# A change to a kernel

A Trainium2 kernel in Tile for eight cores. Each change is traced through the code before it is run; then its result is given, and at the end why.

## The inputs

From the reference program:

~~~python
D_MODEL = 1024
BATCH = 1
SEQ = 512
DEPTH = 1
HEAD_DIM = 64
D_MIX = D_MODEL
D_MIX_A = D_MIX // 2
D_MIX_B = D_MIX - D_MIX_A
N_HEADS_A = D_MIX_A // HEAD_DIM
DIFF_QK_DIM = HEAD_DIM // 2
N_HEADS_B = D_MIX_B // HEAD_DIM
GQA_GROUP = 4
N_KV_B = N_HEADS_B // GQA_GROUP
D_FF = ((8 * D_MODEL // 3 + 127) // 128) * 128
GRID_W = 64
ROPE_THETA = 10000.0
ROPE_AXIS_DIM = HEAD_DIM // 2
N_BUCKETS = 32
MAX_DISTANCE = 128
Q_BLOCK = 128
EPS = 1e-6
COLS_QA = N_HEADS_A * 2 * DIFF_QK_DIM
COLS_KA = N_HEADS_A * 2 * DIFF_QK_DIM
COLS_VA = N_HEADS_A * HEAD_DIM
COLS_QB = N_HEADS_B * HEAD_DIM
COLS_KB = N_KV_B * HEAD_DIM
COLS_VB = N_KV_B * HEAD_DIM
D_IN_PROJ = COLS_QA + COLS_KA + COLS_VA + COLS_QB + COLS_KB + COLS_VB
kernel_name = "hybrid_diffattn_gqa_axialrope_macaron"
_first_inputs = setup_float32
_narrow_inputs = setup_float32
~~~

The reference program's inputs, by name, type and shape, before any split over the cores:

~~~text
x: bfloat16 [1, 512, 1024]
ffn1_norm: bfloat16 [1, 1024]
ffn1_w_gate: bfloat16 [1, 1024, 2816]
ffn1_w_up: bfloat16 [1, 1024, 2816]
ffn1_w_down: bfloat16 [1, 2816, 1024]
mix_norm: bfloat16 [1, 1024]
w_in: bfloat16 [1, 1024, 2304]
lambda_q1: bfloat16 [1, 32]
lambda_k1: bfloat16 [1, 32]
lambda_q2: bfloat16 [1, 32]
lambda_k2: bfloat16 [1, 32]
diff_subln: bfloat16 [1, 64]
q_norm: bfloat16 [1, 64]
k_norm: bfloat16 [1, 64]
rel_bias: bfloat16 [32, 8]
w_out: bfloat16 [1, 1024, 1024]
ffn2_norm: bfloat16 [1, 1024]
ffn2_w_gate: bfloat16 [1, 1024, 2816]
ffn2_w_up: bfloat16 [1, 1024, 2816]
ffn2_w_down: bfloat16 [1, 2816, 1024]
final_norm: bfloat16 [1024]
~~~

## The kernel

This version passes the check below.

~~~python
import math
from contextlib import ExitStack
import numpy as np
import ml_dtypes
import concourse.bass as bass
from concourse import mybir
F32 = mybir.dt.float32
BF = mybir.dt.bfloat16
HF = mybir.dt.float16
AF = mybir.ActivationFunctionType
OP = mybir.AluOpType
AX = mybir.AxisListType
EPS = 1e-6
def input_shard_spec():
    return {
        "x": (None, "core_a", None),
        "ffn1_w_gate": (None, None, ("core_b", "hbm")),
        "ffn1_w_up": (None, None, ("core_b", "hbm")),
        "ffn1_w_down": (None, ("core_b", "hbm"), None),
        "ffn2_w_gate": (None, None, ("core_b", "hbm")),
        "ffn2_w_up": (None, None, ("core_b", "hbm")),
        "ffn2_w_down": (None, ("core_b", "hbm"), None),
        "rel_bias": (None, ("core_a", "core_b", "hbm")),
    }
def _consts():
    bf, hf = ml_dtypes.bfloat16, np.float16
    c = {}
    ident = np.eye(128)
    blk = np.zeros((128, 128))
    blk[:64, :64] = 1
    blk[64:, 64:] = 1
    sel2 = np.zeros((128, 4, 128))
    for R in range(8):
        for q in range(16):
            for h in range(4):
                sel2[R * 16 + q, h, (R // 4) * 64 + q * 4 + h] = 1
    c["cb"] = np.concatenate([blk, ident[::-1]], axis=1).astype(bf)
    c["cs"] = sel2.reshape(128, 512).astype(bf)
    rot = np.zeros((128, 128))
    for i in range(0, 128, 2):
        rot[i + 1, i] = -1.0
        rot[i, i + 1] = 1.0
    pos = np.arange(512)
    inv = 10000.0 ** (-np.arange(0, 32, 2, dtype=np.float32) / 32)
    ang = np.concatenate([(pos // 64)[:, None] * inv, (pos % 64)[:, None] * inv], axis=1)
    ang = np.repeat(ang, 2, axis=1).T
    sel1 = np.zeros((128, 32))
    for R in range(8):
        for q in range(16):
            sel1[R * 16 + q, (R // 4) * 16 + q] = 1
    c["csel"] = sel1.astype(hf)
    c["cf"] = np.concatenate([rot, np.concatenate([np.cos(ang)] * 2), np.concatenate([np.sin(ang)] * 2)], axis=1).astype(hf)
    rel = 511 - np.arange(1024)
    n = np.abs(rel)
    nf = np.maximum(n, 1).astype(np.float32)
    large = 8 + (np.log(nf / np.float32(8)) / np.float32(math.log(16)) * np.float32(8)).astype(np.int32)
    large = np.minimum(large, 15)
    bk = np.where(rel > 0, 16, 0) + np.where(n < 8, n, large)
    c["coh"] = (bk[None, :] == np.arange(32)[:, None]).astype(bf)
    c["cpair"] = np.kron(np.eye(32), np.ones((4, 4))).astype(np.float32)
    return c
def kernel(tc, ins, outs):
    with tc.manual_schedule():
        _body(tc, ins, outs)
ORDER = """
pB x1g6 qk x1g4 x1g3 kz0 kz1 pV x1g1 qr x1g5 sqB t1 S00 vT S30 S01 M00 pssB x1g0 TP30 rB M01 x1g2 S21 x1g7 prot M30
pvt E00 S10 t2 TP21 DA30 vb TP31 M10 E01 TA30 t3 S20 E10 M21 S11 TA01 XA30 TA00 qkB DA21 TP20 M20 XA00 S31 XA01 kBT
TA21 DA20 M11 TA10 XA21 SB0 M31 TA20 E11 SB1 MB0 SB2 DA31 XA20 TQ0 TA11 MB1 DB0 XA10 SB3 TA31 MB2 XA11 AA2 DB1 AA0
XA31 MB3 TB0 DB2 AA1 O10 O12 AA3 EB0 RA0 DB3 RA2 TQ1 CA0 CA2 O13 TB1 OA0 O11 OA2 AB0 TQ2 RA1 EB1 QA2 TB2 CA1 RB0 rS2
OA1 TQ3 OB0 RA3 EB2 TB3 QA1 CA3 AB1 QA0 Y0 OA3 EB3 rS0 Y1 rS1 QA3 RB1 AB2 rA1 rS3 AB3 Y3 RB2 rA3 nA0 Y2 RB3 OB1 nA1
OT0 OB2 nA2 OB3 OT1 nA3 OX0 OX1 OT3 OT2 OX3 OX2
"""
def _body(tc, ins, outs):
    nc = tc.nc
    out = outs[0]
    V, A, T, G, SP = nc.vector, nc.scalar, nc.tensor, nc.gpsimd, nc.sync
    cst = _consts()
    with ExitStack() as es:
        wp = es.enter_context(tc.sbuf_pool(name="wp", bufs=1))
        sb = es.enter_context(tc.sbuf_pool(name="sb", bufs=1))
        wk = es.enter_context(tc.sbuf_pool(name="wk", bufs=4))
        ps = es.enter_context(tc.psum_pool(name="ps", bufs=1))
        def bank(shape, dtype=F32, name="bank"):
            return ps.tile(shape, dtype, tag="bank", bufs=6, name=name)
        def aux(shape, dtype=F32, name="aux"):
            return ps.tile(shape, dtype, tag="aux", bufs=2, name=name)
        def sync_dep(inst, on):
            tc.add_manual_dep(inst.ins, on.ins.name,
                              mybir.DependencyInfo(mybir.DependencyClass.Sync, mybir.DependencyReason.DATA), reason="pace")
        def const(name, dt, eng, after=None):
            arr = cst[name]
            d = nc.inline_tensor(arr, name=name)
            tl = sb.tile(list(arr.shape), dt, name=name)
            i = eng.dma_start(out=tl[:], in_=d[:])
            if after is not None:
                sync_dep(i, after)
            return tl
        A.preload_act_table_set("natural_log_exp_and_others")
        wz = sb.tile([128, 512], BF, name="wz")
        V.memset(wz[:], 0.0)
        grow = sb.tile([24, 128], BF, name="grow")
        G.dma_start(out=grow[0:8, :], in_=ins["ffn1_norm"][0].rearrange("(c p) -> c p", p=128))
        ident = sb.tile([128, 128], BF, name="ident")
        G.memset(ident[:], 0.0)
        G.affine_select(out=ident[:], in_=ident[:], compare_op=OP.not_equal, fill=1.0, base=0,
                        pattern=[[-1, 128]], channel_multiplier=1)
        rb = sb.tile([32, 1], BF, name="rb")
        G.dma_start(out=rb[:], in_=ins["rel_bias"][:, :])
        coh = const("coh", BF, G)
        G.dma_start(out=grow[8:16, :], in_=ins["mix_norm"][0].rearrange("(c p) -> c p", p=128))
        G.dma_start(out=grow[16:24, :], in_=ins["ffn2_norm"][0].rearrange("(c p) -> c p", p=128))
        xt = [sb.tile([128, 1024], BF, name=f"x{t}") for t in range(2)]
        SP.dma_start(out=xt[0][:], in_=ins["x"][0, 0:128, :])
        SP.dma_start(out=xt[1][:], in_=ins["x"][0, 128:256, :])
        wgu1 = wp.tile([128, 8, 1408], BF, name="wgu1", tag="wgu")
        def load_gu(dst, wg, wu, groups, first=None):
            for lo, hi in groups:
                r = slice(lo * 128, hi * 128)
                q = [SP.dma_start(out=dst[:, lo:hi, 0:704], in_=wg[0, r, :].rearrange("(c p) f -> p c f", p=128)),
                     SP.dma_start(out=dst[:, lo:hi, 768:1408], in_=wu[0, r, 0:640].rearrange("(c p) f -> p c f", p=128))]
                if hi == 8:
                    q.append(SP.dma_start(out=dst[:, :, 704:768], in_=wu[0, :, 640:704].rearrange("(c p) f -> p c f", p=128)))
                if first is not None:
                    for i in q:
                        sync_dep(i, first)
        def load_d(dst, wd):
            SP.dma_start(out=dst[:, 0:5, :], in_=wd[0, 0:640, :].rearrange("(b p) d -> p b d", p=128))
            SP.dma_start(out=dst[64:128, 5, :], in_=wd[0, 640:704, :])
        load_gu(wgu1, ins["ffn1_w_gate"], ins["ffn1_w_up"], ((0, 1), (1, 2), (2, 4), (4, 6), (6, 8)))
        ones = sb.tile([128, 128], BF, name="ones")
        G.memset(ones[:], 1.0)
        wd1 = wp.tile([128, 6, 1024], BF, name="wd1")
        G.memset(wd1[0:64, 5, :], 0.0)
        load_d(wd1, ins["ffn1_w_down"])
        sel1 = const("csel", HF, SP)[:]
        pid = SP.partition_id()
        kvo = SP.snap((pid // 4) * 64)
        ho = SP.snap(pid * 64)
        wi = wp.tile([128, 8, 384], BF, name="wi")
        w_in = ins["w_in"][0]
        for k, off in enumerate([ho, 512 + ho, 1536 + ho, 2048 + kvo, 1024 + ho, 2176 + kvo]):
            SP.dma_start(out=wi[:, :, k * 64:(k + 1) * 64],
                         in_=w_in[:, bass.ds(off, 64)].rearrange("(c p) f -> p c f", p=128))
        epst = sb.tile([128, 2], F32, name="epst")
        G.memset(epst[:, 0:1], EPS)
        G.memset(epst[:, 1:2], EPS / 16)
        ones32 = sb.tile([128, 128], F32, name="ones32")
        G.memset(ones32[:], 1.0)
        e0 = sb.tile([128, 1], F32, name="e0")
        G.memset(e0[:], 1.0 / 128)
        gsf = sb.tile([128, 1], F32, name="gsf")
        G.memset(gsf[64:128], 1.0)
        wd2 = wp.tile([128, 6, 1024], BF, name="wd2")
        G.memset(wd2[0:64, 5, :], 0.0)
        hT = sb.tile([128, 6, 256], HF, name="hT")
        G.memset(hT[0:64, 5, :], 0.0)
        h2 = sb.tile([128, 6, 256], BF, name="h2")
        G.memset(h2[0:64, 5, :], 0.0)
        lamv = sb.tile([128, 4, 32], BF, name="lamv")
        for k, nm in enumerate(["lambda_q1", "lambda_k1", "lambda_q2", "lambda_k2"]):
            G.dma_start(out=lamv[:, k, :], in_=ins[nm][0:1, :].broadcast_to([128, 32]))
        gqk = sb.tile([128, 1], BF, name="gqk")
        G.dma_start(out=gqk[0:64], in_=ins["q_norm"][0].rearrange("(p o) -> p o", o=1))
        G.dma_start(out=gqk[64:128], in_=ins["k_norm"][0].rearrange("(p o) -> p o", o=1))
        gsl = sb.tile([128, 1], BF, name="gsl")
        G.dma_start(out=gsl[0:64], in_=ins["diff_subln"][0].rearrange("(p o) -> p o", o=1))
        gf = sb.tile([128, 256], BF, name="gf")
        cb = const("cb", BF, SP)
        blk, flip = cb[:, 0:128], cb[:, 128:256]
        cf = const("cf", HF, SP)
        rot, cos, sin = cf[:, 0:128], cf[:, 128:640], cf[:, 640:1152]
        kz = [sb.tile([128, 512], HF, name=f"kz{m}") for m in range(3)]
        for m in range(3):
            G.memset(kz[m][:], 0.0)
        x2z = sb.tile([128, 8, 2, 32, 4], BF, name="x2z")
        G.memset(x2z[:], 0.0)
        vb = sb.tile([128, 4, 2, 65], BF, name="vb")
        G.memset(vb[:], 1.0)
        gqf = sb.tile([128, 1], F32, name="gqf")
        G.tensor_scalar(out=gqf[0:64], in0=gqk[0:64], scalar1=0.125, scalar2=None, op0=OP.mult)
        G.tensor_scalar(out=gqf[64:128], in0=gqk[64:128], scalar1=1.0, scalar2=None, op0=OP.mult)
        G.tensor_scalar(out=gsf[0:64], in0=gsl[0:64], scalar1=0.8, scalar2=None, op0=OP.mult)
        rotg = sb.tile([128, 128], HF, name="rotg")
        cosg = sb.tile([128, 512], HF, name="cosg")
        def lnexp(outt, ss, scale, eps=0):
            A.activation(out=outt, in_=ss, func=AF.Ln, bias=epst[0:ss.shape[0], eps:eps + 1], scale=scale)
            A.activation(out=outt, in_=outt, func=AF.Exp, scale=-0.5)
        def warm(n, name):
            pw = bank([128, 512], name=name)
            for _ in range(n):
                T.matmul(pw[:], lhsT=wz[:, 0:128], rhs=wz[:], start=True, stop=True, skip_group_check=True)
        warm(6, "pw0")
        ss0 = sb.tile([128, 2], F32, name="ss0")
        junk = sb.tile([128, 1024], BF, name="junk", tag="junk0")
        junkv = sb.tile([128, 1024], BF, name="junkv", tag="junk1")
        A.activation(out=junk[:], in_=xt[0][:], func=AF.Square, accum_out=ss0[:, 0:1])
        xnT = sb.tile([128, 8, 256], HF, name="xnT")
        gT = sb.tile([128, 3, 8], F32, name="gT")
        pT = [bank([128, 4, 256], BF, name=f"pT{k}") for k in range(2)]
        for c in range(8):
            T.transpose(pT[c // 4][:, c % 4, 0:128], xt[0][:, c * 128:(c + 1) * 128], ident[:])
        pg = aux([128, 8], BF, name="pg")
        T.transpose(pg[:], grow[0:8, :], ident[0:8, 0:8])
        g1f = sb.tile([128, 8], F32, name="g1f")
        V.tensor_scalar(out=g1f[:], in0=pg[:], scalar1=1.0 / 16, scalar2=None, op0=OP.mult)
        for c in range(8):
            T.transpose(pT[c // 4][:, c % 4, 128:256], xt[1][:, c * 128:(c + 1) * 128], ident[:])
        for c in range(8):
            if c >= 4:
                A.activation(out=xnT[:, c, :], in_=pT[c // 4][:, c % 4, :], func=AF.Copy, scale=g1f[:, c:c + 1])
            else:
                V.tensor_scalar(out=xnT[:, c, :], in0=pT[c // 4][:, c % 4, :], scalar1=g1f[:, c:c + 1], scalar2=None, op0=OP.mult)
        V.tensor_tensor_reduce(out=junkv[:], in0=xt[1][:], in1=xt[1][:], scale=1.0, scalar=0.0,
                               op0=OP.mult, op1=OP.add, accum_out=ss0[:, 1:2])
        r0 = sb.tile([128, 2], F32, name="r0")
        lnexp(r0[:], ss0[:], 1.0 / 1024)
        A.preload_act_table_set("silu_and_others")
        r16 = sb.tile([128, 2], F32, name="r16")
        V.tensor_scalar(out=r16[:], in0=r0[:], scalar1=16.0, scalar2=None, op0=OP.mult)
        dg = sb.tile([128, 2, 128], F32, name="dg")
        for t in range(2):
            V.tensor_scalar(out=dg[:, t, :], in0=ident[:], scalar1=r16[:, t:t + 1], scalar2=None, op0=OP.mult)
        r128 = sb.tile([128, 2], F32, name="r128")
        V.tensor_scalar(out=r128[:], in0=r0[:], scalar1=128.0, scalar2=None, op0=OP.mult)
        def gu(acc, w, rhs, b, c):
            o = acc[b][:] if b < 5 else acc[b][:]
            if b < 5:
                T.matmul(o[:, 0:256], lhsT=w[:, c, b * 128:(b + 1) * 128], rhs=rhs(c),
                         start=(c == 0), stop=(c == 7), skip_group_check=True)
                return T.matmul(o[:, 256:512], lhsT=w[:, c, 768 + b * 128:896 + b * 128], rhs=rhs(c),
                         start=False, stop=(c == 7), skip_group_check=True)
            else:
                T.matmul(o[:, 0:256], lhsT=w[:, c, 640:768], rhs=rhs(c),
                         start=(c == 0), stop=(c == 7), skip_group_check=True)
        def finish(acc, b, rbt, ht, hs):
            lo = 0 if b < 5 else 64
            n = 128 if b < 5 else 64
            tg = wk.tile([128, 256], F32, name="tg", tag="e0")
            V.tensor_tensor(out=tg[lo:128], in0=acc[b][0:n, 0:256], in1=rbt[0:n, :], op=OP.mult)
            s = wk.tile([128, 256], F32, name="sg", tag="e1")
            A.activation(out=s[lo:128], in_=tg[lo:128], func=AF.Silu)
            def second():
                u = acc[b][:, 256:512] if b < 5 else acc[b][64:128, 0:256]
                V.scalar_tensor_tensor(out=ht[lo:128, b, :], in0=s[lo:128], scalar=hs, in1=u, op0=OP.mult, op1=OP.mult)
            return second
        def swiglu(w, rhs, rbt, ht, hs, KO, M, mid, post=None):
            acc = [bank([128, 512], name=f"acc{b}") for b in range(6)]
            for c in range(KO):
                for b in range(5):
                    i = gu(acc, w, rhs, b, c)
                if c == M - 1:
                    mid()
            if post is not None:
                post(i)
            prev = None
            for b in range(6):
                for c in range(KO if b < 5 else 0, 8):
                    gu(acc, w, rhs, b, c)
                nxt = finish(acc, b, rbt, ht, hs)
                if prev is not None:
                    prev()
                prev = nxt
            prev()
        rb1 = sb.tile([128, 256], F32, name="rb1")
        gmx = sb.tile([128, 8, 1], F32, name="gmx")
        bvec = sb.tile([1, 1024], BF, name="bvec")
        bdram = nc.dram_tensor("bias_vec", [1024], BF)
        bw = sb.tile([128, 896], BF, name="bw")
        def mid1():
            pg = aux([128, 24], BF, name="pg")
            T.transpose(pg[:], grow[:], ident[0:24, 0:24])
            V.tensor_copy(out=gT[:].rearrange("p k c -> p (k c)"), in_=pg[:])
            V.tensor_scalar(out=gmx[:, :, 0], in0=gT[:, 1, :], scalar1=1.0 / 16, scalar2=None, op0=OP.mult)
            prb = aux([128, 256], name="prb")
            for t in range(2):
                T.matmul(prb[:, t * 128:(t + 1) * 128], lhsT=ones32[:], rhs=dg[:, t, :], start=True, stop=True, skip_group_check=True)
            V.tensor_copy(out=rb1[:], in_=prb[:])
            bias_vec()
        def bias_vec():
            pbs = [aux([1, 512], name="pb") for k in range(2)]
            for k in range(2):
                T.matmul(pbs[k][:], lhsT=rb[:], rhs=coh[:, k * 512:(k + 1) * 512], start=True, stop=True)
                A.activation(out=bvec[:, k * 512:(k + 1) * 512], in_=pbs[k][:], func=AF.Copy)
            SP.dma_start(out=bdram[:].rearrange("(o f) -> o f", o=1), in_=bvec[:])
            SP.dma_start(out=bw[:], in_=bass.AP(bdram, 0, [[1, 128], [1, 896]]))
        swiglu(wgu1, lambda c: xnT[:, c, :], rb1, hT, 0.25, 6, 3, mid1)
        A.preload_act_table_set("natural_log_exp_and_others")
        part1 = [[sb.tile([128, 512], HF, name=f"part1_{t}{d}", tag=f"part{t}{d}") for d in range(2)] for t in range(2)]
        rc1 = [[sb.tile([128, 512], HF, name=f"rc1_{t}{d}") for d in range(2)] for t in range(2)]
        hall = [[sb.tile([128, 8, 128], HF, name=f"hall{t}{k}") for k in range(2)] for t in range(2)]
        rall = [sb.tile([128, 8, 32], HF, name=f"rall{t}") for t in range(2)]
        oall = sb.tile([128, 8, 64], BF, name="oall")
        xall = [sb.tile([128, 8, 128], BF, name=f"xall{k}") for k in range(2)]
        rall2 = sb.tile([128, 8, 32], F32, name="rall2")
        part2 = [[sb.tile([128, 512], BF, name=f"part2_{t}{d}", tag=f"part{t}{d}") for d in range(2)] for t in range(2)]
        rc2 = [[sb.tile([128, 512], BF, name=f"rc2_{t}{d}") for d in range(2)] for t in range(2)]
        fall = [sb.tile([128, 8, 256], BF, name=f"fall{k}") for k in range(2)]
        flat = [rc1[t][d] for t in range(2) for d in range(2)] + hall[0] + hall[1] + rall + [oall] + xall + [rall2] + \
               [rc2[t][d] for t in range(2) for d in range(2)] + fall
        cc = es.enter_context(tc.collective(replica_groups=[list(range(8))], shared_outs=[x[:] for x in flat], sems=len(flat)))
        sem_of = {id(x): s for x, s in zip(flat, cc.sems)}
        def send(dst, src, **pat):
            s = sem_of[id(dst)]
            n = cc.remote_dma_broadcast_einops(dst[:], src, remote_sem=s, **pat)
            cc.wait_inc(s, n, acquire=[dst[:]])
        x1p = [bank([128, 8, 2, 16], name=f"x1p{t}") for t in range(2)]
        x1v = [x1p[t][:].rearrange("p c a q -> p c (a q)") for t in range(2)]
        hnT = sb.tile([128, 2, 8, 32], HF, name="hnT")
        sq1 = sb.tile([128, 2, 8, 32], BF, name="sq1")
        x1s = sb.tile([128, 8, 64], F32, name="x1s")
        r1 = sb.tile([128, 2, 32], HF, name="r1")
        r1f = sb.tile([128, 2, 32], F32, name="r1f")
        rnat = sb.tile([128, 512], HF, name="rnat")
        bt = sb.tile([128, 896], F32, name="bt")
        gate = []
        def down1(t, d, bs, pd):
            for b in bs:
                T.matmul(pd[:], lhsT=hT[:, b, t * 128:(t + 1) * 128], rhs=wd1[:, b, d * 512:(d + 1) * 512],
                         start=(b == 0), stop=(b == 5))
        def share1(t, d, pd):
            V.scalar_tensor_tensor(out=part1[t][d][:], in0=pd[:], scalar=r128[:, t:t + 1],
                                   in1=xt[t][:, d * 512:(d + 1) * 512], op0=OP.mult, op1=OP.add)
            send(rc1[t][d], part1[t][d][:], rearrange="R (S q) f -> S (R q) f")
        def gather_x1(t):
            for c in range(8):
                T.matmul(x1p[t][:, c, :, :], lhsT=rc1[t][c // 4][:, (c % 4) * 128:(c % 4 + 1) * 128], rhs=sel1, start=True, stop=True, skip_group_check=True)
            for k in range(2):
                ck = slice(4 * k, 4 * k + 4)
                V.tensor_tensor(out=hnT[:, t, ck], in0=x1v[t][:, ck], in1=gmx[:, ck].broadcast_to([128, 4, 32]), op=OP.mult)
                send(hall[t][k], hnT[:, t, ck].rearrange("p c f -> p (c f)"), repeat="R p f -> S p R f")
            A.activation(out=sq1[:, t], in_=x1v[t], func=AF.Square, scale=1.0 / 16)
        def norm_x1(t):
            pss = aux([128, 32], name="pss1")
            for c in range(8):
                gate.append(T.matmul(pss[:], lhsT=ones, rhs=sq1[:, t, c, :], start=(c == 0), stop=(c == 7)))
            A.activation(out=r1f[:, t], in_=pss[:], func=AF.Ln, bias=epst[:, 1:2], scale=1.0 / 1024)
            A.activation(out=r1[:, t], in_=r1f[:, t], func=AF.Exp, scale=-0.5)
            send(rall[t], r1[:, t], repeat="R p f -> S p R f")
            for a in range(2):
                A.activation(out=x1s[:, :, (2 * a + t) * 16:(2 * a + t + 1) * 16], in_=x1v[t][:, :, a * 16:(a + 1) * 16], func=AF.Copy, scale=0.25)
        def nat_r(t):
            for a in range(2):
                V.tensor_copy(out=rnat[:, (2 * a + t) * 128:(2 * a + t + 1) * 128].rearrange("p (r i) -> p r i", r=8),
                              in_=rall[t][:].rearrange("p r (a i) -> p a r i", a=2)[:, a])
        def proj(p, k, t):
            po = p[:].rearrange("p (a t r i) -> p t a r i", a=2, t=2, r=8)[:, t]
            for c in range(8):
                T.matmul(po, lhsT=wi[:, c, k * 128:(k + 1) * 128],
                         rhs=hall[t][c // 4][:].rearrange("p r (c a i) -> p c a r i", a=2, i=16)[:, c % 4],
                         start=(c == 0), stop=(c == 7), skip_group_check=True)
        for t, d in ((0, 0), (0, 1), (1, 0)):
            pd = bank([128, 512], name="pd1")
            down1(t, d, range(6), pd)
            share1(t, d, pd)
        for h in range(2):
            hs = slice(512 + h * 256, 768 + h * 256)
            pd = bank([128, 256], name="pd1h")
            for b in range(6):
                T.matmul(pd[:], lhsT=hT[:, b, 128:256], rhs=wd1[:, b, hs], start=(b == 0), stop=(b == 5))
            V.scalar_tensor_tensor(out=part1[1][1][:, h * 256:(h + 1) * 256], in0=pd[:], scalar=r128[:, 1:2],
                                   in1=xt[1][:, hs], op0=OP.mult, op1=OP.add)
            if h == 0:
                gather_x1(0)
        send(rc1[1][1], part1[1][1][:], rearrange="R (S q) f -> S (R q) f")
        norm_x1(0)
        lsum = sb.tile([128, 2], F32, name="lsum")
        ljunk = sb.tile([128, 32], F32, name="ljunk")
        for k in range(2):
            V.tensor_tensor_reduce(out=ljunk[:], in0=lamv[:, 2 * k, :], in1=lamv[:, 2 * k + 1, :], scale=1.0, scalar=0.0,
                                   op0=OP.mult, op1=OP.add, accum_out=lsum[:, k:k + 1])
        lexp = sb.tile([128, 2], F32, name="lexp")
        A.activation(out=lexp[:], in_=lsum[:], func=AF.Exp)
        nlam = sb.tile([128, 1], F32, name="nlam")
        V.tensor_tensor(out=nlam[:], in0=lexp[:, 1:2], in1=lexp[:, 0:1], op=OP.subtract)
        V.tensor_scalar(out=nlam[:], in0=nlam[:], scalar1=-0.2, scalar2=None, op0=OP.add)
        G.tensor_scalar(out=rotg[:], in0=rot, scalar1=gqf[:], scalar2=None, op0=OP.mult)
        G.tensor_scalar(out=cosg[:], in0=cos, scalar1=gqf[:], scalar2=None, op0=OP.mult)
        warm(2, "pw1")
        pA = bank([128, 512], name="pA")
        pV = bank([128, 512], name="pV")
        pB = bank([128, 512], name="pB")
        proj(pA, 0, 0)
        gather_x1(1)
        proj(pB, 1, 0)
        norm_x1(1)
        nat_r(0)
        for lo, hi in ((0, 4), (4, 7)):
            pb = aux([128, 512], name="pbt")
            for j in range(lo, hi):
                T.matmul(pb[:, (j - lo) * 128:(j - lo + 1) * 128], lhsT=bw[:, 768 - 128 * j:896 - 128 * j], rhs=flip,
                         start=True, stop=True, skip_group_check=True)
            A.activation(out=bt[:, lo * 128:hi * 128], in_=pb[:, 0:(hi - lo) * 128], func=AF.Copy)
        proj(pV, 2, 0)
        nat_r(1)
        proj(pA, 0, 1)
        wo = wp.tile([128, 8, 1024], BF, name="wo")
        for lo in (0, 64):
            i = SP.dma_start(out=wo[lo:lo + 64], in_=ins["w_out"][0, lo * 8:lo * 8 + 512, :].rearrange("(r p) d -> p r d", p=64))
            sync_dep(i, gate[-1])
        wgu2 = wp.tile([128, 8, 1408], BF, name="wgu2", tag="wgu")
        load_gu(wgu2, ins["ffn2_w_gate"], ins["ffn2_w_up"], ((0, 2), (2, 4), (4, 6), (6, 8)), gate[-1])
        sync_dep(SP.dma_start(out=wd2[:, 0:2, :], in_=ins["ffn2_w_down"][0, 0:256, :].rearrange("(b p) d -> p b d", p=128)), gate[-1])
        sync_dep(SP.dma_start(out=wd2[:, 2:4, :], in_=ins["ffn2_w_down"][0, 256:512, :].rearrange("(b p) d -> p b d", p=128)), gate[-1])
        x1g = sb.tile([128, 8, 64], F32, name="x1g")
        qk = sb.tile([128, 512], HF, name="qk")
        qr = sb.tile([128, 512], HF, name="qr")
        sqB = sb.tile([128, 512], BF, name="sqB")
        vT = sb.tile([128, 512], BF, name="vT")
        rB = sb.tile([128, 512], HF, name="rB")
        rBf = sb.tile([128, 512], F32, name="rBf", tag="junk0")
        t1 = sb.tile([128, 512], HF, name="t1")
        t2 = sb.tile([128, 512], HF, name="t2")
        t3 = sb.tile([128, 512], HF, name="t3")
        qkB = sb.tile([128, 512], HF, name="qkB")
        rz = sb.tile([128, 4, 3], F32, name="rz")
        c2 = sb.tile([128, 4], F32, name="c2")
        nm = sb.tile([128, 4, 3], F32, name="nm")
        oA = sb.tile([128, 4, 64], F32, name="oA")
        o1 = sb.tile([128, 4, 65], F32, name="o1")
        ez = sb.tile([128, 4], F32, name="ez")
        junkm = sb.tile([128, 512], BF, name="junkm", tag="junk1")
        osb = sb.tile([128, 4, 128], BF, name="osb")
        osend = sb.tile([128, 8, 4, 16], BF, name="osend")
        sqA = sb.tile([128, 64], BF, name="sqA")
        ssA = sb.tile([128, 4], F32, name="ssA")
        rA = sb.tile([128, 4], F32, name="rA")
        st = {}
        ops = {}
        def op(name, eng, dur, deps, alloc=(), free=()):
            def deco(f):
                ops[name] = f
                return f
            return deco
        @op("pB", "PE", 1.05, [])
        def _():
            proj(pB, 1, 1)
        @op("pV", "PE", 1.05, ["pB"])
        def _():
            proj(pV, 2, 1)
        @op("vT", "V", 0.6, ["pV"], free=("bank",))
        def _():
            V.tensor_tensor(out=vT[:], in0=pV[:], in1=rnat[:], op=OP.mult)
        @op("pvt", "PE", 0.25, ["vT"], alloc=("aux",))
        def _():
            st["pvt"] = aux([128, 4, 128], BF, name="pvt")
            for g in range(4):
                T.transpose(st["pvt"][:, g, :], vT[:, g * 128:(g + 1) * 128], ident[:])
        @op("vb", "A", 0.5, ["pvt"], free=("aux",))
        def _():
            A.activation(out=vb[:, :, :, 0:64], in_=st["pvt"][:].rearrange("p g (h v) -> p g h v", h=2), func=AF.Copy)
        @op("qk", "V", 0.6, [], free=("bank",))
        def _():
            V.scalar_tensor_tensor(out=qk[:], in0=pA[:], scalar=32 ** -0.25, in1=rnat[:], op0=OP.mult, op1=OP.mult)
        @op("kz0", "V", 0.2, ["qk"])
        def _():
            V.tensor_copy(out=kz[0][0:32, :], in_=qk[64:96, :])
        @op("kz1", "A", 0.52, ["qk"])
        def _():
            A.activation(out=kz[1][32:64, :], in_=qk[96:128, :], func=AF.Copy)
        @op("qr", "V", 0.6, ["pB"], free=("bank",))
        def _():
            V.tensor_tensor(out=qr[:], in0=pB[:], in1=rnat[:], op=OP.mult)
        @op("sqB", "A", 0.52, ["qr"])
        def _():
            A.activation(out=sqB[:], in_=qr[:], func=AF.Square)
        @op("t1", "G", 1.1, ["qr"])
        def _():
            G.tensor_tensor(out=t1[:], in0=qr[:], in1=cosg[:], op=OP.mult)
        @op("prot", "PE", 0.27, ["qr"], alloc=("bank",))
        def _():
            st["prot"] = bank([128, 512], name="prot")
            T.matmul(st["prot"][:], lhsT=rotg[:], rhs=qr[:], start=True, stop=True)
        @op("t2", "V", 0.6, ["prot"], free=("bank",))
        def _():
            V.tensor_tensor(out=t2[:], in0=st["prot"][:], in1=sin, op=OP.mult)
        @op("t3", "V", 0.335, ["t1", "t2"])
        def _():
            V.tensor_tensor(out=t3[:], in0=t1[:], in1=t2[:], op=OP.add)
        @op("pssB", "PE", 0.27, ["sqB"], alloc=("bank",))
        def _():
            st["pssB"] = bank([128, 512], name="pssB")
            T.matmul(st["pssB"][:], lhsT=blk, rhs=sqB[:], start=True, stop=True)
        @op("rB", "A", 1.1, ["pssB"], free=("bank",))
        def _():
            A.activation(out=rBf[:], in_=st["pssB"][:], func=AF.Ln, bias=epst[:, 0:1], scale=1.0 / 64)
            A.activation(out=rB[:], in_=rBf[:], func=AF.Exp, scale=-0.5)
        @op("qkB", "V", 0.335, ["t3", "rB"])
        def _():
            V.tensor_tensor(out=qkB[:], in0=t3[:], in1=rB[:], op=OP.mult)
        @op("kBT", "V", 0.2, ["qkB"])
        def _():
            V.tensor_copy(out=kz[2][0:64, :], in_=qkB[64:128, :])
        for c in range(8):
            @op(f"x1g{c}", "G", 0.41, [])
            def _(c=c):
                G.tensor_scalar(out=x1g[:, c, :], in0=x1s[:, c, :], scalar1=gT[:, 2, c:c + 1], scalar2=None, op0=OP.mult)
        FLIP = {(2, 0), (2, 1), (3, 0), (3, 1)}
        def av(pO, eT, rev, h):
            for kb in range(4):
                T.matmul(pO, lhsT=eT[:, 3 - kb if rev else kb, :], rhs=vb[:, kb, h, :], start=(kb == 0), stop=(kb == 3), skip_group_check=True)
        for g in range(4):
            sl = slice(g * 128, (g + 1) * 128)
            for m in (0, 1):
                @op(f"S{g}{m}", "PE", 0.27, [f"kz{m}"], alloc=("bank",))
                def _(g=g, m=m, sl=sl):
                    pS = bank([128, 512], name="pS")
                    T.matmul(pS[:], lhsT=qk[:, sl], rhs=kz[m][:], start=True, stop=True)
                    st["S", g, m] = pS
                if (g, m) in FLIP:
                    @op(f"M{g}{m}", "V", 0.61, [f"S{g}{m}"], free=("bank",))
                    def _(g=g, m=m):
                        V.tensor_tensor_reduce(out=junkm[:], in0=st["S", g, m][:], in1=bt[:, 384 - 128 * g:896 - 128 * g], scale=-1.0, scalar=3.0e38,
                                               op0=OP.add, op1=OP.min, accum_out=nm[:, g, m:m + 1])
                    @op(f"DA{g}{m}", "G", 0.575, [f"M{g}{m}"], alloc=("D",))
                    def _(g=g, m=m):
                        D = wk.tile([128, 1, 128], BF, name="D")
                        G.tensor_scalar(out=D[:, 0, :], in0=ident[:], scalar1=nm[:, g, m:m + 1], scalar2=None, op0=OP.mult)
                        st["D", g, m] = D
                    @op(f"TP{g}{m}", "PE", 0.527, [f"kz{m}"], alloc=("bank",))
                    def _(g=g, m=m, sl=sl):
                        pE = bank([128, 4, 128], name="pEa")
                        T.matmul(pE[:], lhsT=flip, rhs=bw[:, 128 * g:128 * g + 512], start=True, stop=False, skip_group_check=True)
                        for j in range(4):
                            T.matmul(pE[:, j, :], lhsT=kz[m][:, (3 - j) * 128:(4 - j) * 128], rhs=qk[:, sl], start=False, stop=False, skip_group_check=True)
                        st["TA", g, m] = pE
                    @op(f"TA{g}{m}", "PE", 0.263, [f"DA{g}{m}", f"TP{g}{m}"], free=("D",))
                    def _(g=g, m=m):
                        T.matmul(st["TA", g, m][:], lhsT=ones[:], rhs=st["D", g, m][:].broadcast_to([128, 4, 128]), start=False, stop=True, skip_group_check=True)
                    @op(f"XA{g}{m}", "A", 0.5, [f"TA{g}{m}"], alloc=(f"eT{m}",), free=("bank",))
                    def _(g=g, m=m):
                        eT = wk.tile([128, 4, 128], BF, tag=f"eT{m}", name="eT")
                        A.activation(out=eT[:], in_=st["TA", g, m][:], func=AF.Exp)
                        st["XA", g, m] = eT
                    continue
                @op(f"M{g}{m}", "V", 0.61, [f"S{g}{m}"], alloc=("sb",), free=("bank",))
                def _(g=g, m=m):
                    sbias = wk.tile([128, 512], F32, name="sbias")
                    V.tensor_tensor_reduce(out=sbias[:], in0=st["S", g, m][:], in1=bt[:, 384 - 128 * g:896 - 128 * g], scale=-1.0, scalar=3.0e38,
                                           op0=OP.add, op1=OP.min, accum_out=nm[:, g, m:m + 1])
                    st["b", g, m] = sbias
                @op(f"E{g}{m}", "A", 0.62, [f"M{g}{m}"], alloc=(f"e{m}",), free=("sb",))
                def _(g=g, m=m):
                    e = wk.tile([128, 512], BF, tag=f"e{m}", name="e")
                    A.activation(out=e[:], in_=st["b", g, m][:], func=AF.Exp, scale=-1.0, bias=nm[:, g, m:m + 1])
                    st["e", g, m] = e
                @op(f"TA{g}{m}", "PE", 0.25, [f"E{g}{m}"], alloc=("aux",), free=(f"e{m}",))
                def _(g=g, m=m):
                    pE = aux([128, 4, 128], BF, name="pE")
                    for kb in range(4):
                        T.transpose(pE[:, kb, :], st["e", g, m][:, kb * 128:(kb + 1) * 128], ident[:])
                    st["TA", g, m] = pE
                @op(f"XA{g}{m}", "A", 0.48, [f"TA{g}{m}"], alloc=(f"eT{m}",), free=("aux",))
                def _(g=g, m=m):
                    eT = wk.tile([128, 4, 128], BF, tag=f"eT{m}", name="eT")
                    A.activation(out=eT[:], in_=st["TA", g, m][:], func=AF.Copy)
                    st["XA", g, m] = eT
            @op(f"AA{g}", "PE", 0.27, [f"XA{g}0", f"XA{g}1", "vb"], alloc=("bank",), free=("eT0", "eT1"))
            def _(g=g):
                pO = bank([128, 2, 65], name="pO")
                for m in range(2):
                    av(pO[:, m, :], st["XA", g, m], (g, m) in FLIP, 0)
                st["AA", g] = pO
            @op(f"O1{g}", "A", 0.105, [f"AA{g}"])
            def _(g=g):
                A.activation(out=o1[:, g, :], in_=st["AA", g][:, 0, :], func=AF.Copy)
            @op(f"RA{g}", "V", 0.145, [f"O1{g}"])
            def _(g=g):
                z1 = o1[:, g, 64:65]
                V.reciprocal(out=rz[:, g, 1:2], in_=st["AA", g][:, 1, 64:65])
                V.scalar_tensor_tensor(out=ez[:, g:g + 1], in0=z1, scalar=EPS, in1=z1, op0=OP.mult, op1=OP.mult)
            @op(f"CA{g}", "V", 0.07, [f"RA{g}"])
            def _(g=g):
                V.tensor_scalar(out=c2[:, g:g + 1], in0=o1[:, g, 64:65], scalar1=nlam[:], scalar2=rz[:, g, 1:2], op0=OP.mult, op1=OP.mult)
            @op(f"OA{g}", "V", 0.196, [f"CA{g}"], free=("bank",))
            def _(g=g):
                V.scalar_tensor_tensor(out=oA[:, g, :], in0=st["AA", g][:, 1, 0:64], scalar=c2[:, g:g + 1], in1=o1[:, g, 0:64], op0=OP.mult, op1=OP.add)
            @op(f"QA{g}", "V", 0.145, [f"OA{g}"])
            def _(g=g):
                V.tensor_tensor_reduce(out=sqA[:], in0=oA[:, g, :], in1=oA[:, g, :], scale=1.0 / 64, scalar=0.0,
                                       op0=OP.mult, op1=OP.add, accum_out=ssA[:, g:g + 1])
            @op(f"rS{g}", "V", 0.07, [f"QA{g}"])
            def _(g=g):
                V.tensor_tensor(out=ssA[:, g:g + 1], in0=ssA[:, g:g + 1], in1=ez[:, g:g + 1], op=OP.add)
            if g % 2:
                @op(f"rA{g}", "A", 0.33, [f"rS{g}", f"rS{g - 1}"])
                def _(g=g):
                    A.activation(out=rA[:, g - 1:g + 1], in_=ssA[:, g - 1:g + 1], func=AF.Ln)
                    A.activation(out=rA[:, g - 1:g + 1], in_=rA[:, g - 1:g + 1], func=AF.Exp, scale=-0.5)
            @op(f"nA{g}", "V", 0.163, [f"rA{g | 1}"])
            def _(g=g):
                V.tensor_scalar(out=osb[:, g, 0:64], in0=oA[:, g, :], scalar1=rA[:, g:g + 1], scalar2=None, op0=OP.mult)
            @op(f"SB{g}", "PE", 0.27, ["kBT"], alloc=("bank",))
            def _(g=g, sl=sl):
                pS = bank([128, 512], name="pS")
                T.matmul(pS[:], lhsT=qkB[:, sl], rhs=kz[2][:], start=True, stop=True)
                st["SB", g] = pS
            @op(f"MB{g}", "V", 0.6, [f"SB{g}"], free=("bank",))
            def _(g=g):
                V.tensor_reduce(out=nm[:, g, 2:3], in_=st["SB", g][:], axis=AX.X, op=OP.max, negate=True)
            @op(f"DB{g}", "G", 0.575, [f"MB{g}"], alloc=("D",))
            def _(g=g):
                D = wk.tile([128, 1, 128], BF, name="D")
                G.tensor_scalar(out=D[:, 0, :], in0=ident[:], scalar1=nm[:, g, 2:3], scalar2=None, op0=OP.mult)
                st["D", g] = D
            @op(f"TQ{g}", "PE", 0.264, ["kBT"], alloc=("bank",))
            def _(g=g, sl=sl):
                pE = bank([128, 4, 128], name="pEb")
                for kb in range(4):
                    T.matmul(pE[:, kb, :], lhsT=kz[2][:, kb * 128:(kb + 1) * 128], rhs=qkB[:, sl], start=(kb == 0), stop=False, skip_group_check=True)
                st["TB", g] = pE
            @op(f"TB{g}", "PE", 0.263, [f"DB{g}", f"TQ{g}"], free=("D",))
            def _(g=g):
                T.matmul(st["TB", g][:], lhsT=ones[:], rhs=st["D", g][:].broadcast_to([128, 4, 128]), start=False, stop=True, skip_group_check=True)
            @op(f"EB{g}", "A", 0.5, [f"TB{g}"], alloc=("eT2",), free=("bank",))
            def _(g=g):
                eT = wk.tile([128, 4, 128], BF, tag="eT2", name="eT")
                A.activation(out=eT[:], in_=st["TB", g][:], func=AF.Exp)
                st["XB", g] = eT
            @op(f"AB{g}", "PE", 0.14, [f"EB{g}", "vb"], alloc=("bank",), free=("eT2",))
            def _(g=g):
                pO = bank([128, 65], name="pO")
                av(pO[:], st["XB", g], 0, 1)
                st["AB", g] = pO
            @op(f"RB{g}", "V", 0.08, [f"AB{g}"])
            def _(g=g):
                V.reciprocal(out=rz[:, g, 2:3], in_=st["AB", g][:, 64:65])
            @op(f"OB{g}", "A", 0.16, [f"RB{g}"], free=("bank",))
            def _(g=g):
                A.activation(out=osb[:, g, 64:128], in_=st["AB", g][:, 0:64], func=AF.Copy, scale=rz[:, g, 2:3])
            @op(f"OT{g}", "PE", 0.1, [f"nA{g}", f"OB{g}"], alloc=("aux",))
            def _(g=g):
                pOT = aux([128, 128], BF, name="pOT")
                T.transpose(pOT[:], osb[:, g, :], ident[:])
                st["OT", g] = pOT
            @op(f"OX{g}", "A" if g < 3 else "V", 0.2, [f"OT{g}"], free=("aux",))
            def _(g=g):
                if g < 3:
                    A.activation(out=osend[:, :, g, :], in_=st["OT", g][:].rearrange("p (s i) -> p s i", s=8), func=AF.Copy, scale=gsf[:])
                    return
                V.tensor_scalar(out=osend[:, :, g, :], in0=st["OT", g][:].rearrange("p (s i) -> p s i", s=8), scalar1=gsf[:], scalar2=None, op0=OP.mult)
        for k, d in enumerate(("EB1", "EB2", "EB3", "AB3")):
            @op(f"Y{k}", "PE", 0.264, [d], alloc=("bank",), free=("bank",))
            def _():
                warm(1, "pwY")
        for name in ORDER.split():
            ops.pop(name)()
        send(oall, osend[:].rearrange("p s g i -> p s (g i)"), rearrange="R p S f -> S p R f")
        warm(4, "pw3")
        pYs = [bank([128, 2, 64], name=f"pY{k}") for k in range(4)]
        xs = [sb.tile([128, 2, 4, 4, 32], BF, name=f"xs{k}", tag=f"junk{k}") for k in range(2)]
        x2 = sb.tile([128, 8, 64], F32, name="x2")
        sq2 = sb.tile([128, 8, 64], BF, name="sq2")
        for k in range(2):
            for c0 in (4 * k, 4 * k + 2):
              for c in (c0, c0 + 1):
                for r in range(8):
                    T.matmul(pYs[c // 2][:, c % 2, :], lhsT=wo[:, r, c * 128:(c + 1) * 128], rhs=oall[:, r, :],
                             start=(r == 0), stop=(r == 7), skip_group_check=True)
              for c in (c0, c0 + 1):
                V.scalar_tensor_tensor(out=xs[k][:, :, 0, c % 4, :], in0=pYs[c // 2][:, c % 2, :].rearrange("p (a t) -> p a t", a=2), scalar=gT[:, 2, c:c + 1],
                                       in1=x1g[:, c, :].rearrange("p (a t) -> p a t", a=2), op0=OP.mult, op1=OP.add)
            A.activation(out=xs[k][:, :, 3, :, :], in_=xs[k][:, :, 0, :, :], func=AF.Copy)
            for j in (1, 2):
                V.tensor_copy(out=xs[k][:, :, j, :, :], in_=xs[k][:, :, 0, :, :])
            send(xall[k], xs[k][:].rearrange("p a j c t -> p (a j) (c t)"), rearrange="R p S f -> S p R f")
        for k in range(2):
            ck = slice(4 * k, 4 * k + 4)
            for m in (2 * k, 2 * k + 1):
                V.tensor_tensor(out=x2[:, 2 * m:2 * m + 2, :], in0=pYs[m][:], in1=x1s[:, 2 * m:2 * m + 2, :], op=OP.add)
            A.activation(out=sq2[:, ck, :], in_=x2[:, ck, :], func=AF.Square)
        warm(4, "pw4")
        def rhs2(c):
            return xall[c // 4][:].rearrange("p r (c t i) -> p c t r i", c=4, t=2)[:, c % 4]
        rb2 = sb.tile([128, 256], F32, name="rb2")
        rcol = sb.tile([128, 2], F32, name="rcol")
        late = []
        def post2(i):
            q = [SP.dma_start(out=wd2[64:128, 5, :], in_=ins["ffn2_w_down"][0, 640:704, :]),
                 SP.dma_start(out=wd2[:, 4, :], in_=ins["ffn2_w_down"][0, 512:640, :]),
                 SP.dma_start(out=gf[:], in_=bass.AP(ins["final_norm"], 0, [[0, 32], [256, 4], [1, 256]]))]
            late.extend([const("cs", BF, SP)[:], const("cpair", F32, SP)])
            for k in q:
                sync_dep(k, i)
        def mid2():
            pss = aux([128, 64], name="pss2")
            for c in range(8):
                T.matmul(pss[:], lhsT=ones, rhs=sq2[:, c, :], start=(c == 0), stop=(c == 7))
            r2 = sb.tile([128, 64], F32, name="r2")
            lnexp(r2[:], pss[:], 1.0 / 1024)
            A.preload_act_table_set("silu_and_others")
            rs2 = sb.tile([128, 2, 4, 32], F32, name="rs2")
            for j in range(4):
                V.tensor_copy(out=rs2[:, :, j, :], in_=r2[:].rearrange("p (a t) -> p a t", a=2))
            send(rall2, rs2[:].rearrange("p a j t -> p (a j) t"), rearrange="R p S f -> S p R f")
            V.tensor_copy(out=rb2[:].rearrange("p (t r i) -> p t r i", t=2, r=8), in_=rall2[:].rearrange("p r (t i) -> p t r i", t=2))
        swiglu(wgu2, rhs2, rb2, h2, 1.0, 4, 1, mid2, post2)
        for t in range(2):
            for a in range(2):
                for h in range(4):
                    G.tensor_copy(out=x2z[:, 2 * h:2 * h + 2, t, a * 16:(a + 1) * 16, h], in_=x2[:, 2 * h:2 * h + 2, (2 * a + t) * 16:(2 * a + t + 1) * 16])
        sel2, pair = late
        A.preload_act_table_set("natural_log_exp_and_others")
        prc = aux([128, 2], name="prc")
        for t in range(2):
            T.matmul(prc[:, t:t + 1], lhsT=rb2[:, t * 128:(t + 1) * 128], rhs=e0[:], start=True, stop=True, skip_group_check=True)
        V.tensor_scalar(out=rcol[:], in0=prc[:], scalar1=0.5, scalar2=None, op0=OP.mult)
        def resid2(t):
            pf = aux([128, 256], name="pf")
            for c in range(8):
                T.matmul(pf[:, (c % 2) * 128:(c % 2 + 1) * 128], lhsT=x2z[:, c, t].rearrange("p x h -> p (x h)"), rhs=ident[:],
                         start=(c == 0), stop=False, skip_group_check=True)
            return pf
        def down2(t, d, hs):
            for h in hs:
                pd = bank([128, 256], name="pd2")
                for b in range(6):
                    T.matmul(pd[:], lhsT=h2[:, b, t * 128:(t + 1) * 128], rhs=wd2[:, b, d * 512 + h * 256:d * 512 + (h + 1) * 256],
                             start=(b == 0), stop=(b == 5))
                if h == 0:
                    V.tensor_scalar(out=part2[t][d][:, 0:256], in0=pd[:], scalar1=rcol[:, t:t + 1], scalar2=None, op0=OP.mult)
                else:
                    A.activation(out=part2[t][d][:, 256:512], in_=pd[:], func=AF.Copy, scale=rcol[:, t:t + 1])
            if 1 in hs:
                send(rc2[t][d], part2[t][d][:], rearrange="R (S q) f -> S (R q) f")
        def sum2(t, d, pf):
            for h in range(2):
                T.matmul(pf[:], lhsT=sel2[:, (2 * d + h) * 128:(2 * d + h + 1) * 128], rhs=rc2[t][d][:, h * 256:(h + 1) * 256],
                         start=False, stop=(d == 1 and h == 1), skip_group_check=True)
        ssf = sb.tile([128, 2], F32, name="ssf")
        rf = sb.tile([128, 2], F32, name="rf")
        junkf = sb.tile([128, 256], BF, name="junkf")
        fo = sb.tile([128, 2, 256], BF, name="fo")
        def square(t, pf):
            A.activation(out=junkf[:], in_=pf[:], func=AF.Square, accum_out=ssf[:, t:t + 1])
        def pairs(t):
            pp = bank([128, 1], name="pp")
            T.matmul(pp[:], lhsT=pair[:], rhs=ssf[:, t:t + 1], start=True, stop=True)
            lnexp(rf[:, t:t + 1], pp[:], 1.0 / 1024)
        def final(t, pf):
            V.scalar_tensor_tensor(out=fo[:, t], in0=pf[:], scalar=rf[:, t:t + 1], in1=gf[:], op0=OP.mult, op1=OP.mult)
            send(fall[t], fo[:, t], repeat="R p f -> S p R f")
            for a in range(2):
                (SP if a == 0 or t == 0 else A).dma_start(
                    out=bass.AP(out, (2 * a + t) * 131072, [[256, 64], [16384, 8], [1, 256]]), in_=fall[t][a * 64:(a + 1) * 64, :, :])
        pf0 = resid2(0)
        down2(0, 0, (0, 1))
        down2(0, 1, (0, 1))
        pf1 = resid2(1)
        down2(1, 0, (0, 1))
        sum2(0, 0, pf0)
        sum2(0, 1, pf0)
        square(0, pf0)
        down2(1, 1, (0,))
        pairs(0)
        down2(1, 1, (1,))
        final(0, pf0)
        sum2(1, 0, pf1)
        sum2(1, 1, pf1)
        square(1, pf1)
        pairs(1)
        final(1, pf1)
~~~

## The check

Each version is built for the chip and then run in the instruction-level simulator with its race detector on. The run must end, and the outputs must be finite and agree with the reference within bounds. A version can fail by a data race, a semaphore race, a deadlock, NaN or inf, wrong values, a read of memory that it has not written, or a refusal by the build. The simulator fills memory that was never written with NaN and refuses most reads of bytes that still belong to an earlier tile. Tile gives a tile its slot at its first write; tiles of one tag take their slots in the order in which the code first writes them, while other ready work may be reordered; a deadlock over slots is found when the kernel is built.

## Change 1, to the kernel above

~~~diff
--- before.py
+++ after.py
@@ -4,6 +4,8 @@
 import ml_dtypes
 import concourse.bass as bass
 from concourse import mybir
+from concourse.libnrt import CoreAddress
+from concourse.replica_groups import get_dma_mask_from_physical, logical_to_physical_core_id
 F32 = mybir.dt.float32
 BF = mybir.dt.bfloat16
 HF = mybir.dt.float16
@@ -295,6 +297,8 @@
         part2 = [[sb.tile([128, 512], BF, name=f"part2_{t}{d}", tag=f"part{t}{d}") for d in range(2)] for t in range(2)]
         rc2 = [[sb.tile([128, 512], BF, name=f"rc2_{t}{d}") for d in range(2)] for t in range(2)]
         fall = [sb.tile([128, 8, 256], BF, name=f"fall{k}") for k in range(2)]
+        for t in range(2):
+            G.memset(fall[t][:], 0.0)
         flat = [rc1[t][d] for t in range(2) for d in range(2)] + hall[0] + hall[1] + rall + [oall] + xall + [rall2] + \
                [rc2[t][d] for t in range(2) for d in range(2)] + fall
         cc = es.enter_context(tc.collective(replica_groups=[list(range(8))], shared_outs=[x[:] for x in flat], sems=len(flat)))
@@ -736,9 +740,22 @@
             pp = bank([128, 1], name="pp")
             T.matmul(pp[:], lhsT=pair[:], rhs=ssf[:, t:t + 1], start=True, stop=True)
             lnexp(rf[:, t:t + 1], pp[:], 1.0 / 1024)
+        def gather(t):
+            s = sem_of[id(fall[t])]
+            for arm in tc.SwitchCoreId([mybir.EngineType.Pool], n=128):
+                rank = arm.logical % 8
+                phys = [logical_to_physical_core_id(arm.logical - rank + r, 0) for r in range(8)]
+                to0 = [get_dma_mask_from_physical(phys[r], phys[0]) for r in range(8)]
+                if rank:
+                    dst = CoreAddress.from_physical(phys[0])
+                    cc.remote_dma(fall[t][:, rank, :], fo[:, t], remote_sem=s, pid=dst.pnc, routing_id=dst.rid,
+                                  dma_engine_mask=to0[rank])
+                else:
+                    cc.wait_inc(s, sum(bin(m).count("1") for m in to0[1:]), acquire=[fall[t][:]])
         def final(t, pf):
             V.scalar_tensor_tensor(out=fo[:, t], in0=pf[:], scalar=rf[:, t:t + 1], in1=gf[:], op0=OP.mult, op1=OP.mult)
-            send(fall[t], fo[:, t], repeat="R p f -> S p R f")
+            V.tensor_copy(out=fall[t][:, 0, :], in_=fo[:, t])
+            gather(t)
             for a in range(2):
                 (SP if a == 0 or t == 0 else A).dma_start(
                     out=bass.AP(out, (2 * a + t) * 131072, [[256, 64], [16384, 8], [1, 256]]), in_=fall[t][a * 64:(a + 1) * 64, :, :])
~~~

### Trace

1. Hunks in order.
- The imports bring in `CoreAddress`, `get_dma_mask_from_physical` and `logical_to_physical_core_id`.
- After `fall` is created, `G.memset(fall[t][:], 0.0)` runs for t = 0, 1. Each tile is [128, 8, 256] BF, 4096 bytes per partition. No new tile, tag or bank appears.
- A new `gather(t)` uses `sem_of[id(fall[t])]`, a 128-arm switch on Pool, `cc.remote_dma` from `fo[:, t]` into `fall[t][:, rank, :]`, and `cc.wait_inc` in the other branch.
- In `final`, the broadcast `send(fall[t], ...)` is replaced by a VectorE copy into `fall[t][:, 0, :]` and a call to `gather(t)`. The two output DMAs per t remain.

2. Imports: are the names defined before use? All three are imported at module level and used only in `gather`. Whether they take these arguments is decided in library code that is left out.

3. Space: `fall` already existed as two 4096-byte tiles per partition. The memset brings its first write forward, but the pool `sb` has bufs=1 and each `fall{k}` has its own name and therefore its own slot. Nothing grows.

4. Memset legality: `G.memset` writes SBUF in BF, and GpSimd may write SBUF; only PSUM is closed to it. The neighbours on Pool are earlier memsets and gain multiplies, then `rotg`. Their bytes differ from `fall`, so the rule about Q7 cores reading each other's output does not apply.

5. Can the memset on core 0 overtake a remote write into the same bytes? The memset stands before `cc = es.enter_context(tc.collective(... shared_outs=[x[:] for x in flat] ...))`, and `fall` is in `flat`. Tile therefore sees a local write to a shared output before the collective is entered. How the ready signal is ordered after that write is in builder code not printed. Causally, a peer's first send into `fall` needs `fo[:, 0]`. That needs `pf0`, which needs `rc2`, filled by core 0's own `send(rc2[t][d], ...)`. Core 0 reaches that send after long Pool work, including `G.tensor_copy(out=x2z...)`, queued behind the memset. Core 0's part2 does not read x2z, however, so that exact chain is not complete.
 An earlier one is: `x1g` on Pool feeds `xs`, then `xall`, then every peer's FFN. Pool is described as strict FIFO per Q7, although each core only starts an instruction after its own share of the previous one. `x1g` covers all 128 partitions and its semaphore needs all eight cores, each past its own memset share. The memset precedes every remote write in time, so this question closes by the chain through `x1g`.

6. Copy of slot 0: `V.tensor_copy(out=fall[t][:, 0, :], in_=fo[:, t])`. Both sides are [128, 256] BF in SBUF, start at partition 0, and share a dtype. `fo[:, t]` is written by the preceding VectorE instruction; Tile puts the semaphore there. On core 0 the slot takes columns 0..255, while peers write columns 256·rank onward, rank 1 to 7. Bytes 0..511 against 512..4095 per partition: no overlap between the local copy and the arrivals. The copy also runs on every core, rank 0 or not.

7. Arms by hand. First, arm.logical = 0: rank = 0, `arm.logical - rank` = 0, phys lists logical cores 0..7. The branch taken is `cc.wait_inc(s, sum(... to0[1:]))`. Arm 3: rank 3, the same eight cores, and `cc.remote_dma(fall[t][:, 3, :], fo[:, t], ... dma_engine_mask=to0[3])` to phys[0]. Arm 7: rank 7, slot 7. Arm 127: rank 7, base 120. Slots 1..7 are each sent by exactly one core, and slot 0 is local.

8. Semaphore: is the awaited count what the peers add? Core 0 waits for the sum of set bits over `to0[1]`..`to0[7]`, and each peer sends with that same mask. The DMA page of the Trainium skill says that participating engines each post a +1, which fits a popcount. How `remote_dma` turns its mask into increments is not printed. All seven contributions are summed before the wait, so early engines of one peer cannot stand in for another's bytes. t = 0 and t = 1 use separate semaphores, one per tile of `flat`. No one increments s on cores 1..7, and no wait exists there.
 Python calls `wait_inc` once per rank-0 arm, sixteen times per t. If it kept a running total, later arms would differ, but arm 0 comes first of the rank-0 arms, so a run on cores 0..7 is unaffected.

9. Deadlock: inside `gather`, peers wait on nothing that core 0 does there. Core 0's Pool blocks until seven sends arrive. What does Pool hold back meanwhile? After `gather(0)` Pool has only `gather(1)`. `sum2(1, ...)`, `square(1)` and `pairs(1)` use PE and ScalarE. A peer's `rc2[1]` data from core 0 must not be queued behind this wait. `down2(1, 1, (1,))` with its send stands before `final(0, pf0)` in code, so that send is issued earlier. No cycle shows.

10. Ordering of the output DMAs on core 0: they read `fall[t][a * 64:(a + 1) * 64, :, :]`, and the acquire names `fall[t][:]`, so they follow the wait. On cores 1..7 they follow the VectorE copy and the memset. Every byte read is written: slot 0 by the copy, slots 1..7 by the memset. That is no NaN and no unwritten read.

11. Which values go to `out` on cores 1..7? Take core 3. The passing code ran `send(fall[t], fo[:, t], repeat="R p f -> S p R f")`, whose dimensions R and S gave every core all eight ranks' blocks. Now nothing is addressed to core 3: every destination is `phys[0]`. Its `fall[0][:, 0, :]` holds core 3's own `fo`, belonging in slot 3, and slots 1..7 hold 0.0.
 The store `bass.AP(out, (2 * a + t) * 131072, [[256, 64], [16384, 8], [1, 256]])` has no rank condition. Core 3 thus writes its own sixteen-row block at rank 0's position in each 128-row block, and zeros at the other seven. Seven eighths of its `out` are zero and the remaining eighth belongs to other rows. Only core 0's `out` is complete.

12. Is that read by the check? `input_shard_spec` names shards for inputs only, and no printed line restricts the outputs to core 0. The check says the outputs must agree with the reference. If all eight cores' tensors are compared, seven are finite and wrong; if only rank 0's is taken, they do not matter. The deciding harness line is left out.

13. Weighing: the memset, slots, counts and acquire hold on core 0, with builder details of `remote_dma` open. The definite effect on the page is that cores 1..7 store finite, incorrect outputs, where the earlier version stored the whole result on every core. The forecast is wrong values, with a substantial chance of a pass should only core 0's output be compared.

Verdict before the run: it gives wrong values (chance of passing: 43 in 100).

### Result

The version passed the check.

## Why change 1 passed

A near version read memory that it had not written, or went out of bounds:

~~~text
concourse.bass_interp.WorkerFailure: Worker process crashed during simulation: 2 (exit code 1), 3 (exit code 1), 4 (exit code 1), 5 (exit code 1), 6 (exit code 1), 7 (exit code 1)
Worker 2 raised RuntimeError: Attempt to read data for sbuf tensor fall0_429 (id: 91) accessed memory that's partially uninitialized
(The other workers' errors are in this exception's `raised`, and on stderr.)
~~~

From that version to this one:

~~~diff
--- before.py
+++ after.py
@@ -298,4 +298,6 @@
         rc2 = [[sb.tile([128, 512], BF, name=f"rc2_{t}{d}") for d in range(2)] for t in range(2)]
         fall = [sb.tile([128, 8, 256], BF, name=f"fall{k}") for k in range(2)]
+        for t in range(2):
+            G.memset(fall[t][:], 0.0)
         flat = [rc1[t][d] for t in range(2) for d in range(2)] + hall[0] + hall[1] + rall + [oall] + xall + [rall2] + \
                [rc2[t][d] for t in range(2) for d in range(2)] + fall
~~~

The likeliest place to break is what cores other than rank 0 store. `gather` sends only to `phys[0]`, so on those cores nothing remote fills `fall[t]`, while the output DMAs still read `fall[t][a * 64:(a + 1) * 64, :, :]`, all eight slots, without a rank condition.

Locally only `V.tensor_copy(out=fall[t][:, 0, :], in_=fo[:, t])` writes slot 0. Without the memset, slots 1 to 7 are never written; worker 2 said so of `fall0_429`: "partially uninitialized". `G.memset(fall[t][:], 0.0)`, the only difference from the near version, gives every byte a value. The rule, that a read needs written bytes, comes from the message.

Rank 0's result holds because each rank 1 to 7 fills its own slot, and `cc.wait_inc(s, sum(...), acquire=[fall[t][:]])` makes later reads of the tile wait for the seven senders' total. That call only declares the gain and occupies no engine. The arms announce different totals and the join pads to the largest; the run shows the padding let the other ranks end.

Those ranks store seven zero slots and one of their own, yet the run passed, so the comparison likely does not reject their outputs. The near run lists crashes for ranks 1 to 6, not 0; it does not explain rank 7's absence.

On a chip. No chip run of this version is shown, and a pass in the simulator leaves that open.

The trace in hindsight. Step 13 went wrong. It turned step 11's finding, true of the code, that every destination is `phys[0]`, into a failure, although step 12 had left open whether those outputs are compared. The added `G.memset(fall[t][:], 0.0)` has use only for cores that receive nothing; it and the rank-0 destination suggest that their output was meant to be filler, which should have weighed towards a pass. Step 10 had the real risk and the line that closes it.

Step 9 is false: "Core 0's Pool blocks until seven sends arrive". `cc.wait_inc` executes nothing by default; later accesses of `acquire=` wait. Step 8's "No one increments s on cores 1..7, and no wait exists there" holds of the peers' sends only: an access after the join waits for the largest announced total, and the join pads the other arms' count up to it. The running total that step 8 allows for does not arise, since each arm announces its own count.

Step 5's closing claim that `x1g` shows the memset finished rests on Pool order, and that order supports it: `x1g` spans all 128 partitions, and each core runs its own share in order.

To carry over. When an all-to-all send becomes a gather to one core, list for each other core who writes every byte its unchanged stores read; then treat whether those cores' outputs are compared as a separate question, and read an added fill of the destination as evidence on it.
